# A change to a kernel

A Trainium2 kernel in raw Bass. Each change is traced through the code before it is run; then its result is given, and at the end why.

## The inputs

From the reference program:

~~~python
D_MODEL = 1024
BATCH = 1
SEQ = 128
DEPTH = 2
DEC_BATCH = 1
DEC_SEQ = 1024
PAST_LEN = 256
GRID_W = 64
D_HY = 512
HY_ORDER = 2
HY_EMB = 33
HY_FFN = 64
HY_FAST_DECAY = 0.3
HY_SLOW_DECAY = 1.5
HY_TARGET = 1e-2
AT_HEADS = 4
AT_DH = 64
AT_DV = 2 * AT_DH
D_AT = AT_HEADS * AT_DV
Q_BLOCK = 128
ROPE_BASE = 10000.0
D_PL = 512
POOL_WINDOWS = (2, 4, 8, 16)
POOL_GC = D_PL // 4
N_BRANCH = 3
NORM_EPS = 1e-6
IN_SPLITS = (3 * D_HY, D_HY, AT_HEADS * 2 * AT_DH, AT_HEADS * 2 * AT_DH, AT_HEADS * AT_DV, D_AT, D_PL, D_PL, N_BRANCH * D_MODEL)
D_IN = 3 * D_HY + D_HY + 2 * AT_HEADS * 2 * AT_DH + AT_HEADS * AT_DV + D_AT + 2 * D_PL + N_BRANCH * D_MODEL
kernel_name = "hybrid_hyena_diffattn_pool_dit_step"
F32 = jnp.float32
_drawn_inputs = setup_inputs
def setup_inputs(seed: int = 0) -> dict:
    key = jax.random.key(seed)
    ks = iter(jax.random.split(key, 40))
    def nrm(shape, s):
        return jax.random.normal(next(ks), shape, F32) * s
    D = D_MODEL
    return {
        'x_prompt': nrm((BATCH, SEQ, D), 1.0),
        'x_sample': nrm((DEC_BATCH, DEC_SEQ, D), 1.0),
        'cache_k': nrm((DEC_BATCH, DEPTH, PAST_LEN, AT_HEADS, 2, AT_DH), 1.0),
        'cache_v': nrm((DEC_BATCH, DEPTH, PAST_LEN, AT_HEADS, AT_DV), 1.0),
        'c': nrm((DEC_BATCH, D), 1.0),
        'c_ctx': nrm((D,), 1.0),
        'norm_g': 1.0 + nrm((DEPTH, D), 0.05),
        'w_ada': nrm((DEPTH, D, 3 * D), 0.5 * D ** -0.5),
        'b_ada': nrm((DEPTH, 3 * D), 0.02),
        'w_in': nrm((DEPTH, D, D_IN), D ** -0.5),
        'hy_conv_w': nrm((DEPTH, 3, 3 * D_HY), 0.5),
        'hy_conv_b': nrm((DEPTH, 3 * D_HY), 0.02),
        'hy_f_w1': nrm((DEPTH, HY_EMB, HY_FFN), HY_EMB ** -0.5),
        'hy_f_b1': nrm((DEPTH, HY_FFN), 0.1),
        'hy_f_w2': nrm((DEPTH, HY_FFN, HY_FFN), HY_FFN ** -0.5),
        'hy_f_b2': nrm((DEPTH, HY_FFN), 0.1),
        'hy_f_w3': nrm((DEPTH, HY_FFN, 2 * HY_ORDER * D_HY), HY_FFN ** -0.5),
        'hy_freq': 1.0 + nrm((DEPTH, 2, HY_FFN), 0.1),
        'hy_bias': nrm((DEPTH, HY_ORDER, D_HY), 0.5),
        'q_norm_g': 1.0 + nrm((DEPTH, AT_DH), 0.05),
        'k_norm_g': 1.0 + nrm((DEPTH, AT_DH), 0.05),
        'lam_q': nrm((DEPTH, 2, AT_DH), 0.1),
        'lam_k': nrm((DEPTH, 2, AT_DH), 0.1),
        'subln_g': 1.0 + nrm((DEPTH, AT_DV), 0.05),
        'pool_w': nrm((DEPTH, 4, POOL_GC, POOL_GC), POOL_GC ** -0.5),
        'pool_scale': 1.0 + nrm((DEPTH, D_PL), 0.1),
        'w_hy_o': nrm((DEPTH, D_HY, D), D_HY ** -0.5),
        'w_at_o': nrm((DEPTH, D_AT, D), D_AT ** -0.5),
        'w_pl_o': nrm((DEPTH, D_PL, D), D_PL ** -0.5),
        'w_out': nrm((DEPTH, D, D), D ** -0.5),
    }
def setup_inputs(seed=0):
    import zlib
    import numpy as np
    out = dict(_drawn_inputs(seed))
    spreads = {}
    factors = {'cache_k': 4.847,
     'cache_v': 4.224,
     'hy_conv_b': 31.905,
     'hy_f_w1': 9.304,
     'hy_f_b1': 24.27,
     'hy_f_w2': 9.015,
     'hy_f_b2': 23.571,
     'hy_f_w3': 10.3,
     'hy_freq': 23.27,
     'q_norm_g': 8.0,
     'lam_q': 8.0,
     'lam_k': 8.0,
     'subln_g': 8.0,
     'pool_scale': 3.858}
    for name, (base, spread) in spreads.items():
        noise = np.random.default_rng([zlib.crc32(name.encode()), seed]).standard_normal(out[name].shape)
        drawn = base * np.exp(spread * noise) if base else spread * noise
        out[name] = __import__('jax').numpy.asarray(drawn.astype(out[name].dtype))
    for name, factor in factors.items():
        out[name] = (out[name] * factor).astype(out[name].dtype)
    return out
~~~

## The kernel

This version passes the check below. Parts that the changes do not touch are left out, as marked.

~~~python
import math
from contextlib import ExitStack, contextmanager
import numpy as np
import concourse.bass as bass
from concourse import mybir
ALU = mybir.AluOpType
ACT = mybir.ActivationFunctionType
AX_X = mybir.AxisListType.X
F32 = mybir.dt.float32
F32R = mybir.dt.float32r
P = 128
D_MODEL = 1024
DEPTH = 2
TS = 1024
TP = 128
NT = TS + TP
PAST = 256
KD = D_MODEL // P
BR = 512
CT = BR // P
HEADS = 4
DH = 64
# ... lines 23 to 25 left out
FOLD = TS // 2
NK = FOLD // P
# ... lines 28 to 30 left out
N_BRANCH = 3
# ... lines 32 to 40 left out
N_PAR = _n
# ... lines 42 to 46 left out
class Chain:
    def __init__(self, eng, sem):
        self.eng, self.sem, self.base, self.n = eng, sem, 0, 0
# ... lines 50 to 52 left out
    def settle(self):
        self.eng.wait_ge(self.sem, self.base + self.n)
# ... lines 55 to 60 left out
        self.base, self.n = start + per * i, 0
        yield
        assert self.n == per, (self.n, per)
        self.base, self.n = 0, start + per * count
class Phase:
    def __init__(self, nc, ctx, name):
        self.nc, self.ctx, self.name, self.sems = nc, ctx, name, []
    def sb(self, name, shape, dt=F32):
        return self.ctx.enter_context(self.nc.sbuf_tensor(f"{self.name}_{name}", shape, dt))
# ... lines 70 to 86 left out
def project(pe, outs, wh, wl, xh, xl, kt, ready=None, at=lambda k: k):
    for k in range(kt):
        if ready is not None:
            ready(k)
        for n, (w, x) in enumerate(((wh, xh), (wh, xl), (wl, xh))):
            for out, cols in outs:
# ... lines 93 to 98 stand in the diff
    with ExitStack() as top:
        def keep(name, shape, dt=F32):
            return top.enter_context(nc.sbuf_tensor(name, shape, dt))
        def scratch(name, shape, dt=F32):
            return nc.dram_tensor(name, shape, dt).ap()
        ps = top.enter_context(nc.psum_tensor("ps", [P, 8, 512], F32))
        par = keep("par", [P, N_PAR])
        mod = keep("mod", [P, 24, 2])
        ident = keep("ident", [P, P])
        ones = keep("ones", [P, P])
        def pr(name, rows=P):
            a, b = PARS[name]
            return par[0:rows, a:b]
        x_state = scratch("x_state", [DEPTH + 1, P, KD, NT])
        mix = scratch("mix", [7, CT, P, NT])
        qk = scratch("qk", [2, HEADS, P, NT])
        vrows = scratch("vrows", [9, P, BR])
        gates = scratch("gates", [N_BRANCH * KD, P, NT])
        H_dram = scratch("H_dram", [DEPTH, 2, 8, P, 3, BR])
        Hp_dram = scratch("Hp_dram", [DEPTH, 2, P, 3, BR])
        hinv = scratch("hinv", [DEPTH, 2, P, CT * 2])
        tables = scratch("tables", [32, 2, P, BR])
        split = scratch("split", [TILES_F, 2, P, NK, P])
        with phase(nc, "start") as ph:
            s_in = ph.sem("in")
            with nc.Block() as block:
                @block.sync
                def _(sp):
                    sp.dma_start(ident[:], A["ident"]).then_inc(s_in, 16)
                    sp.dma_start(ones[:], A["ones"]).then_inc(s_in, 16)
                    sp.wait_ge(s_in, 32)
# ... lines 130 to 136 stand in the diff
            fold = aux[:, 0:2 * CT * FOLD].rearrange("p (a c n) -> p a c n", a=2, c=CT)
            with ExitStack() as hctx:
                def sb(name, shape, dt=F32, ctx=hctx):
                    return ctx.enter_context(nc.sbuf_tensor(name, shape, dt))
                hh = sb("hh", [P, KD, NT], F32R)
                hl = sb("hl", [P, KD, NT], F32R)
                fraw = sb("w_raw", [P, KD, P])
                fwh = sb("w_high", [P, 2, KD, P], F32R)
                fwl = sb("w_low", [P, 2, KD, P], F32R)
                with ExitStack() as qctx:
                    craw = sb("craw", [P, PAST // P, 2, 2, DH], ctx=qctx)
# ... lines 148 to 159 stand in the diff
                merged = hctx.enter_context(nc.sbuf_tensor("merged", [P, KD, NT], F32))
# ... lines 161 to 168 stand in the diff
def reduce_and_sin(dve, chain, pre, ang, cyc, bias, freq):
    chain(dve.tensor_scalar(ang.rearrange("p (c n) -> p c n", c=3), pre, bias, freq, ALU.add, ALU.mult))
    chain(dve.tensor_scalar(cyc, ang, 1.0 / (2 * math.pi), ROUNDER, ALU.mult, ALU.add))
    chain(dve.tensor_scalar(cyc, cyc, ROUNDER, None, ALU.subtract))
# ... lines 173 to 179 stand in the diff
    NG = GA + GB
    with phase(nc, "fspec") as ph:
        fpar = ph.sb("fpar", [P, 4])
# ... lines 183 to 187 left out
        both = ph.sb("both", [P, CT, 2, NT])
# ... lines 189 to 191 left out
        fold = ph.sb("fold", [P, 4, FOLD])
# ... lines 193 to 209 left out
        S = {n: ph.sem(n) for n in names}
# ... lines 211 to 240 left out
        with nc.Block() as block:
# ... lines 242 to 373 left out
            def _(pe):
# ... lines 375 to 398 left out
                def turn(n, ct, f):
# ... lines 400 to 408 left out
                    bank = ps[:, 6 + g % 2, :]
# ... lines 410 to 423 left out
                def spectrum(n, s):
# ... lines 425 to 436 left out
                    arr = ((0, 2), (1, 3))[8 <= t < 16][t % 2]
                    rows = rows_of(t)
                    mid_row = t in (0, 2, 16)
                    bank = ps[:, m % 2, :]
# ... lines 441 to 449 left out
                for i in range(NT // P):
                    last = pe.matmul(ps[:, 5, i:i + 1], xs[0][:, i * P:(i + 1) * P], ones[:, 0:1], start=True, stop=True)
# ... lines 452 to 459 left out
                for n in range(NU):
                    for s in range(NS):
# ... lines 462 to 466 left out
                        if n + 1 < NU:
                            if 2 <= s <= 9:
# ... lines 469 to 474 stand in the diff
                dve.memset(xp[:, 1, 0:DEPTH * HY_FFN], 0.0).then_inc(S["w2z"], 1)
                dve.wait_ge(S["net"], 112)
                dve.wait_ge(S["pre"], 1)
                reduce_and_sin(dve, chain, pre, ang, cyc, fpar[:, 0:1], fpar[:, 2:3]).then_inc(S["ang"], 1)
                def modulation(i):
# ... lines 480 to 482 left out
                    for st in range(2):
                        if 2 * i + st:
                            dve.wait_ge(S["ada"], 2 * i + st)
                        dve.tensor_tensor_reduce(waste, araw[:, i % 3], condb[:, st], 1.0, 0.0, ALU.mult, ALU.add,
                                                 modn[:, i, st:st + 1]).then_inc(S["ada"], 1)
# ... lines 488 to 511 left out
                def folds(n, ct, f):
# ... lines 513 to 520 left out
                    if f in (1, 3):
                        dve.tensor_copy(buf[:, 0:1], src[:, (0, FOLD)[f // 2]:(0, FOLD)[f // 2] + 1]).then_inc(S["fold"], 1)
                        dve.tensor_tensor(buf[:, 1:], src[:, near], src[:, far], ALU.add if f == 3 else ALU.subtract
                                          ).then_inc(S["fold"], 1)
# ... lines 525 to 541 left out
                def low_part(n, ct, f):
                    g = group(n, ct, f)
                    dve.wait_ge(S["evh"], g + 1)
                    bank, cols = ps[:, 6 + g % 2, :], slice(ct * P, (ct + 1) * P)
# ... lines 546 to 632 left out
                    pool.tensor_tensor(both[:, ct, 0], t[:, 0], t[:, 1], ALU.add).then_inc(S["both"], 1)
                    pool.tensor_tensor(both[:, ct, 1], t[:, 0], t[:, 1], ALU.subtract).then_inc(S["both"], 1)
# ... lines 635 to 643 left out
            def _(act):
# ... lines 645 to 675 left out
                def high_part(n, ct, f):
                    g = group(n, ct, f)
                    act.wait_ge(S["tr"], g + 1)
                    bank, cols = ps[:, 6 + g % 2, :], slice(ct * P, (ct + 1) * P)
                    if f < 4:
                        if n and ct == 0:
                            act.wait_ge(S["H"], (n - 1) * NS + (NS if f in (1, 3) else 9))
                        nc.scalar.copy(xh[:, f, :, cols], bank.rearrange("p (k c) -> p k c", c=P)).then_inc(S["evh"], 1)
# ... lines 684 to 709 left out
                for n in range(NU):
                    for s in range(NS):
# ... lines 712 to 722 left out
                        if n + 1 < NU:
                            if s == 1:
                                w3_high(n + 1)
                            if s in (4, 6, 8, 10):
# ... lines 727 to 733 stand in the diff
    CACHE_T = PAST // P
    with phase(nc, "qkv") as ph:
        wv = ph.sb("wv", [P, KD, BR])
# ... lines 737 to 750 left out
        sq, by_cos, turned, swapped, rstd = qraw[:, 0], qraw[:, 1], kraw[:, 0], kraw[:, 1], kraw[:, 0]
        cos, sin, rot = low[:, 0], low[:, 1], low[:, 2:4]
        names = ("par", "w0", "w1", "in", "wv", "cos", "sin", "sw", "mean", "root", "spr", "rstd", "fac", "z", "hf", "nhi", "nlo",
                 "hi", "lo", "mm", "ev", "sum", "rt", "rc", "wide", "sp6", "spread", "bycos", "turn", "added", "qr", "st0", "st1",
                 "wvh", "wvl", "vmm", "vev", "vst0", "vst1", "dve", "gains", "lam", "lps", "lexp", "q")
        S = {n: ph.sem(n) for n in names}
# ... lines 757 to 767 left out
        with nc.Block() as block:
            @block.sync
            def _(sp):
                def load_x(k):
                    if k >= 4:
                        sp.wait_ge(S["nlo"], k - 3)
                    sp.dma_start(xk(k), x_state[l, :, k]).then_inc(s_x[k], 16)
                def load_w(t):
# ... lines 776 to 778 left out
                    sp.dma_start(raws[t % 2][:] if t <= NQ else raws[0][:], src).then_inc(s_w[t % 2], 16)
# ... lines 780 to 785 left out
                def store(t):
                    sp.wait_ge(S["qr"], t + 1)
                    sp.dma_start(qk.rearrange("a h p n -> (a h) p n")[t], rot[:, t % 2]).then_inc(s_st[t % 2], 16)
                def store_v(t):
                    sp.wait_ge(S["vev"], t + 1)
                    sp.dma_start(vrows[t], out[:, t % 2]).then_inc(s_vst[t % 2], 16)
                sp.dma_start(par[:], A["par"][l]).then_inc(S["par"], 16)
# ... lines 793 to 814 left out
                sp.dma_start(raws[0][:], A["w_mg"][l, 1]).then_inc(s_w[0], 16)
# ... lines 816 to 821 left out
                for t, dst in enumerate((qraw, kraw)):
                    for c in range(2):
                        for d in range(2):
                            sp.dma_start(dst[d * DH:(d + 1) * DH, c], qk[t, 0][c * DH:(c + 1) * DH, :]).then_inc(S["q"], 16)
                for t in range(CACHE_T):
                    src = A["cache_k"][l, t * P:(t + 1) * P, 0:P].rearrange("p (c n) -> p c n", c=2)
                    for d in range(2):
                        sp.dma_start(craw[:, t, :, d], src).then_inc(S["q"], 16)
                for t in range(2, TT):
                    store_v(t)
                sp.dma_start(O["new_v"][l], out[:, (TT - 1) % 2]).then_inc(s_vst[0], 16)
                sp.wait_ge(s_vst[0], 16 * 6)
                sp.wait_ge(s_vst[1], 16 * 4)
                sp.wait_ge(s_w[0], 16 * 6)
# ... lines 836 to 846 stand in the diff
                        if k == 0:
                            pe.wait_ge(S["hi"], b + 1)
                        for n, (w, x) in enumerate(((fwh, hh), (fwh, hl), (fwl, hh))):
# ... lines 850 to 856 left out
                def queries(t, half):
# ... lines 858 to 861 left out
                    for k in range(half * KD // 2, (half + 1) * KD // 2):
                        for n, (w, x) in enumerate(((fwh, hh), (fwh, hl), (fwl, hh))):
# ... lines 864 to 895 left out
                def spread(t):
                    pe.wait_ge(S["wide"], t + 1)
                    for n in range(TT):
                        if n == 8:
                            pe.wait_ge(S["sp6"], t + 1)
                        last = pe.matmul(ps[:, 6 + (n // 4) % 2, (n % 4) * P:(n % 4 + 1) * P],
                                         wide[:, n * P:(n + 1) * P], ident[:], start=True, stop=True)
# ... lines 903 to 913 left out
                for t in range(2, TT):
                    for half in range(2):
                        value(t, half)
                    if t == 4:
                        pe.wait_ge(S["qr"], NQ)
# ... lines 919 to 924 stand in the diff
                    act.wait_ge(s_w[t % 2], 16 * (t // 2) + 16)
                    if t >= 2:
                        act.wait_ge(S["mm"], t - 1)
                    nc.scalar.copy(fwh[:, t % 2], raws[t % 2][:]).then_inc(S["hi"], 1)
                def modulated(k):
                    act.wait_ge(S["z"], k + 1)
                    for st, cols in streams:
                        nc.scalar.activation(xk(k)[:, cols], xk(k)[:, cols], ACT.Identity, bias=mod[:, k, st:st + 1],
                                             scale=fac[:, k, st:st + 1]).then_inc(S["hf"], 1)
                def rounded(k):
                    act.wait_ge(S["hf"], 2 * k + 2)
                    nc.scalar.copy(hh[:, k], xk(k)).then_inc(S["nhi"], 1)
# ... lines 937 to 1015 left out
            def _(dve):
# ... lines 1017 to 1028 left out
                dve.tensor_copy(gains[:, HEADS:NQ], pr("k_g").to_broadcast([P, HEADS])).then_inc(S["gains"], 1)
                dve.tensor_tensor(lam[0:DH, 0:2], pr("lam_q", DH), pr("lam_k", DH), ALU.mult).then_inc(S["lam"], 1)
# ... lines 1031 to 1035 left out
                def rest(k):
                    dve.wait_ge(S["nhi"], k + 1)
                    dve.tensor_tensor(hl[:, k], xk(k), hh[:, k].bitcast(F32), ALU.subtract).then_inc(S["nlo"], 1)
# ... lines 1039 to 1072 left out
                chain(dve.tensor_tensor(lam[:, 3:4], lam[:, 3:4], lam[:, 2:3], ALU.subtract))
                chain(dve.tensor_tensor(lam[:, 3:4], lam[:, 3:4], pr("lam_init"), ALU.subtract))
PAD = 8
# ... lines 1076 to 1082 stand in the diff
        cw = ph.sb("cw", [P, 12, 4])
        pu = ph.sb("pu", [P, 2, WPL])
        grow = ph.sb("grow", [P, 2, WPL])
# ... lines 1086 to 1091 left out
        names = ("cw", "pw", "w0", "w1", "hi", "lo", "mm", "ev", "zero", "used", "st0", "st1", "sh0", "sh1", "pm", "pmm", "pout",
                 "pst0", "pst1", "y0", "y1", "gated", "zst0", "zst1", "dve",
                 "fold", "cond", "ain0", "ain1", "ada", "bada")
        S = {n: ph.sem(n) for n in names}
        s_w, s_st, s_sh, s_pst = (S["w0"], S["w1"]), (S["st0"], S["st1"]), (S["sh0"], S["sh1"]), (S["pst0"], S["pst1"])
        s_y, s_zst = (S["y0"], S["y1"]), (S["zst0"], S["zst1"])
        raws = (raw0, fraw)
# ... lines 1099 to 1102 left out
        def gated_at(i):
            return mix[(5, 6, 1)[i // CT], i % CT]
# ... lines 1105 to 1108 left out
        with nc.Block() as block:
            @block.sync
            def _(sp):
                def load_w(t):
                    if t >= 3:
                        sp.wait_ge(S["lo"], t - 1)
                    sp.dma_start(raws[t % 2][:], A["w_mix"][l, t]).then_inc(s_w[t % 2], 16)
# ... lines 1116 to 1175 left out
            def _(pe):
# ... lines 1177 to 1203 left out
                for t in range(T_END):
                    proj(t, 0)
                    if 0 <= t - T_PL - 3 < CT:
                        pool_mix_rest(t - T_PL - 3)
# ... lines 1208 to 1213 stand in the diff
                def high(t):
                    if t >= 2:
                        act.wait_ge(s_w[t % 2], 16 * (t // 2))
                        act.wait_ge(S["mm"], t - 1)
                    nc.scalar.copy(fwh[:, t % 2], raws[t % 2][:]).then_inc(S["hi"], 1)
# ... lines 1219 to 1244 left out
                def pool_out(g):
# ... lines 1246 to 1250 left out
                    nc.scalar.activation(pout[:, g % 2, 0:TS].rearrange("p (c n) -> p c n", c=2), ps[:, 6:8, :], ACT.Copy,
                                         scale=pr("pool_scale")[:, g:g + 1]).then_inc(S["pout"], 1)
                def pool_out_rest(g):
                    act.wait_ge(S["pmm"], 2 * g + 2)
                    nc.scalar.activation(pout[:, g % 2, TS:NT], ps[:, 6, 0:TP], ACT.Copy,
                                         scale=pr("pool_scale")[:, g:g + 1]).then_inc(S["pout"], 1)
# ... lines 1257 to 1277 left out
            def _(dve):
# ... lines 1279 to 1315 left out
                for st in range(2):
                    at = mod[:, 2 * KD:3 * KD, st]
                    dve.tensor_tensor(at, at, pr("b_ada")[:, 2 * KD:3 * KD], ALU.add).then_inc(S["bada"], 1)
# ... lines 1319 to 1345 left out
                for i in range(NZ):
                    gated(i)
                    if i == 3:
                        dve.wait_ge(S["used"], T_PL)
# ... lines 1350 to 1356 stand in the diff
        xh = ph.sb("xh", [P, 2, NK, BR], F32R)
        xl = ph.sb("xl", [P, 2, NK, BR], F32R)
        xp = ph.sb("xp", [P, BR])
# ... lines 1360 to 1371 left out
        names = ("small", "dp", "hp", "x", "tr", "evh", "evl", "cp", "sum", "sth", "stl", "mm", "zt", "gp", "zh", "zl", "h0", "h1", "hx", "d0",
                 "d1", "d2", "d3", "ptr", "pxp", "pfwd", "pp", "pz", "pinv", "pev", "evS", "vb", "xv", "T", "odd", "yd", "fold", "ninv")
        S = {n: ph.sem(n) for n in names}
        s_h, s_d = (S["h0"], S["h1"]), (S["d0"], S["d1"], S["d2"], S["d3"])
        KT = (0, 2, 1, 3)
# ... lines 1377 to 1382 left out
        def Y(o):
            return 4 * o
# ... lines 1385 to 1391 left out
        with nc.Block() as block:
            @block.sync
            def _(sp):
                def matrix(o, s):
# ... lines 1396 to 1400 left out
                    for i, dst in enumerate((dh, dl)):
                        sp.dma_start(dst[:, s % 4, 0:n].bitcast(F32), tables[s, i][:, 0:n]).then_inc(s_d[s % 4], 16)
                def spectrum_in(o, p):
                    if 8 * o + p >= 2:
                        sp.wait_ge(S["zt"], 8 * o + p - 1)
                    sp.dma_start(hs[:, p % 2], H_dram[l, o, TILES[p], :, 0:2]).then_inc(s_h[p % 2], 16)
                    if p == 4:
                        sp.dma_start(hx[:], H_dram[l, o, 0, :, 2]).then_inc(S["hx"], 16)
                for o in range(2):
                    for s in range(2):
                        matrix(o, s)
                    if o == 0:
                        sp.dma_start(inv[:], hinv[l].rearrange("o p c -> p o c")).then_inc(S["small"], 16)
# ... lines 1414 to 1422 left out
                    sp.dma_start(hp, Hp_dram[l, o]).then_inc(S["hp"], 16)
# ... lines 1424 to 1434 left out
                    sp.dma_start(x[:], mix[o].rearrange("c p n -> p c n")).then_inc(S["x"], 16)
# ... lines 1436 to 1442 left out
            def _(pe):
                def turn(o, arr):
                    base = (X, Y)[arr](o)
                    if o == 1 and arr == 1:
                        pe.wait_ge(S["odd"], CT)
                    for ct in range(CT):
                        if o == 1:
                            pe.wait_ge(S["fold"], 4 * ct + 4)
                        for i, kt in enumerate(KT):
                            last = pe.transpose(ps[:, base + i, ct * P:(ct + 1) * P], fold[:, arr, ct, kt * P:(kt + 1) * P],
                                                ident[:])
                            if ct == CT - 1:
                                last.then_inc(S["tr"], 1)
                def forward(o, p):
                    i, base = p % 4, 16 * (p // 4)
                    for n, b in enumerate(parts(p)):
                        s = (0 if p < 4 else 12) + 2 * i + n
                        if p < 4:
                            arr, k0, nk = 1 - b, 0, NK
                            if i == 0:
                                pe.wait_ge(S["evl"], 8 * o + 4 * arr + 4)
# ... lines 1464 to 1468 left out
                        else:
                            (arr, k0), nk = star(p, b), NK // 2
# ... lines 1471 to 1483 left out
                def back(o, s, cts, first, last_one):
                    if s < 12:
                        slot, base = 2 * (4 + s - 8) + 1, Y(o)
                        pe.wait_ge(S["zl"], 16 * o + 2 * (s - 8) + 1)
                    elif s < 24:
                        slot, base = 2 * (s - 20), Y(o)
                        pe.wait_ge(S["zl"], 16 * o + 8 + 2 * (s - 20) + 1)
                    elif s < 28:
                        slot, base = 2 * (4 + s - 24), X(o)
                    else:
                        slot, base = 2 * (s - 28) + 1, X(o)
# ... lines 1495 to 1502 left out
                for o in range(2):
# ... lines 1504 to 1535 left out
                        back(o, s, every, s == 24, False).then_inc(S["mm"], 1)
                    pe.wait_ge(S["zl"], 16 * o + 16)
                    for ct in range(CT):
# ... lines 1539 to 1544 stand in the diff
                    base = (X, Y)[arr](o)
                    for i, kt in enumerate(KT):
                        act.wait_ge(S["tr"], 8 * o + 4 * arr + 4)
                        if kt < 2:
                            nc.scalar.copy(fold[:, arr, kt, :], ps[:, base + i, :]).then_inc(S["cp"], 1)
                        nc.scalar.copy(xh[:, arr, kt, :], ps[:, base + i, :]).then_inc(S["evh"], 1)
# ... lines 1551 to 1554 left out
                def star_high(o):
                    act.wait_ge(S["mm"], NB * o + 8)
                    act.wait_ge(S["sum"], 8 * o + 8)
                    for arr, k in ((0, 0), (0, 1), (1, 2), (1, 3), (0, 2), (0, 3), (1, 0), (1, 1)):
                        nc.scalar.copy(xh[:, arr, k, :], fold[:, arr, k, :]).then_inc(S["sth"], 1)
                for o in range(2):
# ... lines 1561 to 1577 left out
                    for ct in range(CT):
                        nc.scalar.mul(fold[:, 0, ct, :], ps[:, Y(o) + ct, :], inv[:, o, 2 * ct:2 * ct + 1]
                                      ).then_inc(S["evS"], 1)
# ... lines 1581 to 1589 left out
            def _(dve):
# ... lines 1591 to 1595 left out
                def turned_low(o, arr):
                    base = (X, Y)[arr](o)
# ... lines 1598 to 1601 left out
                def stars(o, arr):
                    base = (X, Y)[arr](o)
# ... lines 1604 to 1643 left out
                for o in range(2):
# ... lines 1645 to 1673 left out
                    for ct in range(CT):
                        dve.wait_ge(S["evS"], CT * o + ct + 1)
# ... lines 1676 to 1685 left out
                    for ct in range(CT):
                        dve.wait_ge(S["T"], CT * o + ct + 1)
                        bank = ps[:, X(o) + ct, :]
                        dve.scalar_tensor_tensor(out=odd[:, ct, 0:FOLD], in0=bank, scalar=inv[:, o, 2 * ct:2 * ct + 1],
                                                 in1=x[:, ct, 0:FOLD], op0=ALU.mult, op1=ALU.mult)
                        dve.scalar_tensor_tensor(out=odd[:, ct, FOLD:TS], in0=bank[:, ::-1],
# ... lines 1692 to 1695 left out
                        if o == 0:
                            dve.wait_ge(S["yd"], ct + 1)
                            halves(dve, fold[:, :, ct], v[:, ct], S["fold"])
def halves(dve, dst, src, sem):
    Q = FOLD // 2
# ... lines 1701 to 1707 stand in the diff
    KT, VT = KEYS // P, NKEY // P
    G = 2
    UNITS = [(u, u * P, 0, KEYS) for u in range(QT)] + [(QT, TS, KEYS, TP)]
# ... lines 1711 to 1714 left out
    with phase(nc, "attn") as ph:
        vraw = kraw[:].rearrange("p c n -> p (c n)")[:, 0:VT * P].rearrange("p (t n) -> p t n", n=P)
# ... lines 1717 to 1721 left out
        wh = ph.sb("wh", [P, 3, KT, P], F32R)
        wl = ph.sb("wl", [P, 3, KT, P], F32R)
# ... lines 1724 to 1739 left out
        S = {n: ph.sem(n) for n in names}
# ... lines 1741 to 1769 left out
        with nc.Block() as block:
# ... lines 1771 to 1840 left out
            def _(pe):
# ... lines 1842 to 1926 left out
                def sums(h, g):
# ... lines 1928 to 1944 left out
                def body(h, last):
# ... lines 1946 to 1987 left out
                    sums(h, NPV - 2)
# ... lines 1989 to 1993 left out
                    sums(h, NPV - 1)
                    gate(h, c, 0)
                    spread(h, NPV - 1)
# ... lines 1997 to 2002 stand in the diff
                    act.dma_start(fraw[:], A["w_mg"][l, t]).then_inc(S["fw"], 16)
                def gate_high(t, b):
                    act.wait_ge(S["fw"], 16 * t + 16)
                    nc.scalar.copy(fwh[:, b], fraw[:]).then_inc(S["fhi"], 1)
# ... lines 2007 to 2017 left out
                def split_keys(h):
                    act.wait_ge(S["q"], NLOAD * h + 16)
                    act.wait_ge(S["s"], NX * h + 1)
                    nc.scalar.copy(kh[:, :, 0:TS], kraw[:, :, 0:TS]).then_inc(S["kh"], 1)
                    nc.scalar.copy(kh[:, :, KEYS:NKEY], kraw[:, :, TS:NT]).then_inc(S["kh"], 1)
# ... lines 2023 to 2035 left out
                def high(h, u, f):
# ... lines 2037 to 2040 left out
                    nc.scalar.copy(weights(wh, u, at, cnt),
                                   ps[:, T_BANK, 0:cnt * P].rearrange("p (k c) -> p k c", c=P)
                                   ).then_inc(S["wh"], 1)
# ... lines 2044 to 2121 left out
            def _(dve):
                chain = Chain(dve, S["dve"])
                dve.sem_inc(S["wl"], 1)
# ... lines 2125 to 2133 left out
                def split(h):
# ... lines 2135 to 2167 left out
                def low(h, u, f):
                    dve.wait_ge(S["wh"], f_all * h + F_OF[u] + f + 1)
                    at, cnt = fills[u][f]
                    dve.tensor_tensor(weights(wl, u, at, cnt),
                                      ps[:, T_BANK, 0:cnt * P].rearrange("p (k c) -> p k c", c=P),
                                      weights(wh, u, at, cnt).bitcast(F32), ALU.subtract
                                      ).then_inc(S["wl"], 1)
# ... lines 2175 to 2186 left out
                def body(h):
                    split(h)
# ... lines 2189 to 2192 left out
                    for u in range(1, NU):
# ... lines 2194 to 2197 left out
                        low(h, u - 1, 0)
                        maximum(h, u, 1)
                        low(h, u - 1, 1)
# ... lines 2201 to 2203 left out
                        low(h, u - 1, 2)
                    scale(h, NPV - 3)
                    low(h, NU - 1, 0)
                    means(h, NPV - 2)
                    scale(h, NPV - 2)
                    means(h, NPV - 1)
                    scale(h, NPV - 1)
# ... lines 2211 to 2217 stand in the diff
        wh = ph.sb("wh", [P, 2, CT, P], F32R)
        wl = ph.sb("wl", [P, 2, CT, P], F32R)
        yin = ph.sb("yin", [P, 2, NT])
        gate = ph.sb("gate", [P, 2, NT])
        names = ("w0", "w1", "hi", "lo", "z", "y0", "y1", "yh", "yl", "g0", "g1", "p", "t", "wo", "woh", "wol", "mh", "ml")
        S = {n: ph.sem(n) for n in names}
# ... lines 2224 to 2232 left out
        with nc.Block() as block:
            @block.sync
            def _(sp):
                def load_w(i):
                    if i >= 2:
                        sp.wait_ge(S["lo"], i - 1)
                    sp.dma_start(raw[:, i % 2], A["w_o"][l, i // KD, i % KD]).then_inc(s_w[i % 2], 16)
                def load_gate(i):
# ... lines 2241 to 2244 left out
                    sp.dma_start(gate[:, i % 2], gates[i]).then_inc(s_g[i % 2], 16)
                def load_y(q):
                    if q >= CT + 2:
                        sp.wait_ge(S["yl"], q - 1)
                    sp.dma_start(yin[:, q % 2], mix[4 + q // CT, q % CT]).then_inc(s_y[q % 2], 16)
# ... lines 2250 to 2256 left out
                for i in range(2, NP):
                    if i + 1 < NP:
                        load_w(i + 1)
                    if i == 2 * KD:
                        sp.dma_start(wo[:], A["w_out"][l, 0:2].rearrange("t p k c -> p t k c")).then_inc(S["wo"], 16)
# ... lines 2262 to 2267 left out
            def _(pe):
                def product(i, ks):
# ... lines 2270 to 2274 left out
                    for k in ks:
# ... lines 2276 to 2278 left out
                        for n, (w, x) in enumerate(((wh, hh), (wh, hl), (wl, hh))):
                            if k == 0 and n == 2:
                                pe.wait_ge(S["lo"], i + 1)
                            for dst, cols in chunks(banks(b)):
                                last = pe.matmul(dst, w[:, b, k, :], x[:, q, cols], start=(k == 0 and n == 0),
# ... lines 2284 to 2294 stand in the diff
                    act.wait_ge(s_w[i % 2], 16 * (i // 2) + 16)
                    if i >= 2:
                        act.wait_ge(S["z"], i - 1)
                    nc.scalar.copy(wh[:, i % 2], raw[:, i % 2]).then_inc(S["hi"], 1)
                def y_high(q):
# ... lines 2300 to 2303 left out
                    nc.scalar.copy(hh[:, block_of(q)], y_of(q)).then_inc(S["yh"], 1)
# ... lines 2305 to 2310 left out
                for i in range(NP):
# ... lines 2312 to 2317 left out
                    if 0 <= m < CT:
                        act.wait_ge(S["t"], KD + m + 1)
                        act.wait_ge(S["z"], 2 * KD)
                        nc.scalar.copy(hh[:, CT + m], merged[:, m]).then_inc(S["mh"], 1)
                        if m < 2:
                            if m == 0:
                                act.wait_ge(S["wo"], 16)
                            nc.scalar.copy(woh[:, m], wo[:, m]).then_inc(S["woh"], 1)
            @block.gpsimd
            def _(pool):
# ... lines 2328 to 2331 left out
                for m in range(2):
                    pool.wait_ge(S["woh"], m + 1)
                    pool.tensor_tensor(wol[:, m], wo[:, m], woh[:, m].bitcast(F32), ALU.subtract).then_inc(S["wol"], 1)
            @block.vector
            def _(dve):
                def y_low(q):
                    dve.wait_ge(S["yh"], q + 1)
                    dve.tensor_tensor(hl[:, block_of(q)], y_of(q), hh[:, block_of(q)].bitcast(F32), ALU.subtract
# ... lines 2340 to 2342 left out
                for i in range(NP):
# ... lines 2344 to 2346 left out
                    dst = merged[:, m] if i < KD else gate[:, b]
# ... lines 2348 to 2350 left out
                    if i >= KD:
                        dve.wait_ge(S["p"], i + 1)
                        dve.tensor_tensor(merged[:, m], merged[:, m], gate[:, b], ALU.add).then_inc(S["t"], 1)
                    q = (i // KD + 1) * CT + m - 2
                    if 2 <= m < 2 + CT and q < N_BRANCH * CT:
                        y_low(q)
                    c = i - 2 * KD - 2
                    if 0 <= c < CT:
# ... lines 2359 to 2365 stand in the diff
        sq = ph.sb("sq", [P, 2, NT])
        acc = ph.sb("acc", [P, NT])
        gcol = ph.sb("gcol", [P, KD, 2])
        names = ("w0", "w1", "x0", "x1", "st0", "st1", "mh", "ml", "hi", "lo", "mm", "gc", "xo", "sq", "acc", "ssm")
        S = {n: ph.sem(n) for n in names}
# ... lines 2371 to 2375 left out
        with nc.Block() as block:
            @block.sync
            def _(sp):
                def load(m):
                    b = m % 2
                    if m >= 2:
                        if m >= 4:
                            sp.wait_ge(S["lo"], m - 3)
                        sp.dma_start(raw[:, b], A["w_out"][l, m]).then_inc(s_w[b], 16)
                        sp.wait_ge(s_st[b], 32 * (m // 2))
                        sp.wait_ge(S["sq"], m - 1)
                    sp.dma_start(x[:, b], x_state[l, :, m, :]).then_inc(s_x[b], 16)
# ... lines 2388 to 2400 left out
            def _(act):
                def high(m):
# ... lines 2403 to 2405 left out
                    nc.scalar.copy(wh[:, b], raw[:, b]).then_inc(S["hi"], 1)
# ... lines 2407 to 2411 left out
                for k in range(CT, KD):
                    nc.scalar.copy(mh[:, place(k)], merged[:, k]).then_inc(S["mh"], 1)
# ... lines 2414 to 2418 left out
            def _(pool):
                def low(m):
                    b = m % 2
                    pool.wait_ge(S["hi"], m - 1)
                    pool.tensor_tensor(wl[:, b], raw[:, b], wh[:, b].bitcast(F32), ALU.subtract).then_inc(S["lo"], 1)
# ... lines 2424 to 2432 left out
            def _(pe):
                def product(m):
# ... lines 2435 to 2438 left out
                    ready = (lambda k: pe.wait_ge(S["ml"], k - CT + 1) if k >= CT else None) if m == 0 else None
                    project(pe, chunks(ps[:, 3 * b:3 * b + 3, :]), wh[:, b], wl[:, b], mh, ml, KD, ready, place
# ... lines 2441 to 2444 left out
                for n in range(TT):
                    pe.matmul(ps[:, 6, n:n + 1], acc[:, n * P:(n + 1) * P], ones[:, 0:1], start=True, stop=True)
                pe.wait_ge(S["sq"], KD)
                for n in range(TT):
# ... lines 2449 to 2454 stand in the diff
                for k in range(CT, KD):
                    dve.wait_ge(S["mh"], k - CT + 1)
                    dve.tensor_tensor(ml[:, place(k)], merged[:, k], mh[:, place(k)].bitcast(F32), ALU.subtract
                                      ).then_inc(S["ml"], 1)
                dve.wait_ge(S["gc"], 1)
                for m in range(KD):
# ... lines 2461 to 2463 left out
                    bank = ps[:, 3 * b:3 * b + 3, :]
                    three = x[:, b, :].rearrange("p (c n) -> p c n", c=3)
                    cut = TS - 2 * CH
                    for part, st in ((slice(0, cut), 1), (slice(cut, CH), 0)):
                        dve.scalar_tensor_tensor(out=three[:, 2, part], in0=bank[:, 2, part], scalar=g[:, st:st + 1],
                                                 in1=three[:, 2, part], op0=ALU.mult, op1=ALU.add)
                    dve.scalar_tensor_tensor(out=three[:, 0:2], in0=bank[:, 0:2, 0:CH], scalar=g[:, 1:2],
                                             in1=three[:, 0:2], op0=ALU.mult, op1=ALU.add).then_inc(S["xo"], 1)
                dve.wait_ge(S["ssm"], 1)
                dve.tensor_copy(sums[:], ps[:, 6, 0:TT]).then_inc(S["ssm"], 1)
                dve.wait_ge(S["ssm"], 2)
                dve.tensor_tensor(sums[:], sums[:], ps[:, 6, TT:2 * TT], ALU.add)
# ... lines 2476 to 2566 left out
def lay_out(I):
    w_in = I["w_in"]
    cols = lambda a, b: _tiles(w_in[:, :, a:b])
    A = {}
# ... lines 2571 to 2591 left out
    par = np.zeros((DEPTH, P, N_PAR), np.float32)
# ... lines 2593 to 2612 left out
def kernel(**inputs):
# ... lines 2614 to 2617 left out
    A = {n: nc.dram_tensor(f"in_{n}", a.shape, F32, kind="ExternalInput").ap() for n, a in arrays.items()}
    shapes = {"y": (P, KD, NT), "new_k": (DEPTH, TP, BR), "new_v": (DEPTH, TP, BR)}
    O = {n: nc.dram_tensor(f"out_{n}", s, F32, kind="ExternalOutput").ap() for n, s in shapes.items()}
# ... lines 2621 to 2625 left out
~~~

## The check

Each version is built for the chip and then run in the instruction-level simulator with its race detector on. The run must end, and the outputs must be finite and agree with the reference within bounds. A version can fail by a data race, a semaphore race, a deadlock, NaN or inf, wrong values, a read of memory that it has not written, or a refusal by the build. The simulator fills memory that was never written with NaN and refuses most reads of bytes that still belong to an earlier tile.

## Change 1, to the kernel above

~~~diff
--- before.py
+++ after.py
@@ -93,6 +93,9 @@
                 last = pe.matmul(out, w[:, k, :], x[:, at(k), cols], start=(k == 0 and n == 0),
                                  stop=(k == kt - 1 and n == 2))
     return last
+def hold_clock(pe, bank, still, count):
+    for _ in range(count):
+        pe.matmul(bank[:, 0:P], still[:], still[:], start=True, stop=True)
 def chunks(ps):
     return [(ps[:, c, 0:CH], slice(c * CH, (c + 1) * CH)) for c in range(3)]
 def build(nc, A, O):
@@ -130,7 +133,7 @@
         modn = keep("modn", [P, 2 * KD, 2])
         cond_kept = scratch("cond_kept", [P, 2, D_MODEL])
         sums = keep("sums", [P, NT // P])
-        filters(nc, A, ps, modn, cond_kept, ident, ones, sums, x_state, H_dram, Hp_dram, hinv, split)
+        filters(nc, A, ps, ident, modn, cond_kept, ident, ones, sums, x_state, H_dram, Hp_dram, hinv, split)
         with nc.Fori(0, DEPTH) as l, nc.sbuf_tensor("low", [P, CT, NT], F32) as low, \
                 nc.sbuf_tensor("aux", [P, 4 * WHY], F32) as aux:
             qraw, kraw = (aux[:, 2 * i * NT:2 * (i + 1) * NT].rearrange("p (c n) -> p c n", c=2) for i in range(2))
@@ -148,12 +151,12 @@
                     lam = sb("lam", [P, 4], ctx=qctx)
                     gain = sb("gain", [P, 1], ctx=qctx)
                     with nc.sbuf_tensor("w_raw1", [P, KD, P], F32) as raw1:
-                        keys_values(nc, A, O, l, ps, par, pr, modn, mod, ident, ones, sums, x_state, hh, hl, low, qraw, kraw,
+                        keys_values(nc, A, O, l, ps, ident, par, pr, modn, mod, ident, ones, sums, x_state, hh, hl, low, qraw, kraw,
                                     craw, (fraw, raw1), fwh, fwl, lam, gain, qk, vrows)
-                    attention(nc, A, O, l, ps, pr, ident, ones, qk, vrows, mix, hh, hl, low, qraw, kraw, craw, fraw, fwh,
+                    attention(nc, A, O, l, ps, ident, pr, ident, ones, qk, vrows, mix, hh, hl, low, qraw, kraw, craw, fraw, fwh,
                               fwl, lam, gain, gates, tables)
-                mixers_in(nc, A, l, ps, pr, mod, modn, cond_kept, hh, hl, low, aux, fold, fraw, fwh, fwl, mix)
-            long_conv(nc, A, l, ps, ident, low, fold, mix, H_dram, Hp_dram, hinv, tables)
+                mixers_in(nc, A, l, ps, ident, pr, mod, modn, cond_kept, hh, hl, low, aux, fold, fraw, fwh, fwl, mix)
+            long_conv(nc, A, l, ps, ident, ident, low, fold, mix, H_dram, Hp_dram, hinv, tables)
             with ExitStack() as hctx:
                 hh = hctx.enter_context(nc.sbuf_tensor("hh2", [P, KD, NT], F32R))
                 hl = hctx.enter_context(nc.sbuf_tensor("hl2", [P, KD, NT], F32R))
@@ -161,8 +164,8 @@
                 wo = hctx.enter_context(nc.sbuf_tensor("w_out_raw", [P, 2, KD, P], F32))
                 woh = hctx.enter_context(nc.sbuf_tensor("w_out_high", [P, 2, KD, P], F32R))
                 wol = hctx.enter_context(nc.sbuf_tensor("w_out_low", [P, 2, KD, P], F32R))
-                branches_out(nc, A, l, ps, low, hh, hl, mix, merged, wo, woh, wol, gates)
-                output(nc, A, O, l, ps, mod, merged, hh, hl, wo, woh, wol, ones, sums, x_state)
+                branches_out(nc, A, l, ps, ident, low, hh, hl, mix, merged, wo, woh, wol, gates)
+                output(nc, A, O, l, ps, ident, mod, merged, hh, hl, wo, woh, wol, ones, sums, x_state)
 UNITS_F = 2 * DEPTH
 TILES_F = 17
 F_ORDER = tuple(range(8)) + (16,) + tuple(range(8, 16))
@@ -173,7 +176,7 @@
     for part in (TWO_PI_A, TWO_PI_B, TWO_PI_C):
         chain(dve.scalar_tensor_tensor(out=ang, in0=cyc, scalar=-part, in1=ang, op0=ALU.mult, op1=ALU.add))
     return dve.tensor_scalar(ang, ang, PI_IN, -PI_IN, ALU.min, ALU.max)
-def filters(nc, A, ps, modn, cond_kept, ident, ones, sums, x_state, H_dram, Hp_dram, hinv, split):
+def filters(nc, A, ps, still, modn, cond_kept, ident, ones, sums, x_state, H_dram, Hp_dram, hinv, split):
     NU, NS = UNITS_F, TILES_F
     NA = 2 * KD
     GA, GB = 3 * CT, 2 * CT
@@ -469,6 +472,7 @@
                                 hidden_to_taps(n + 1, (s - 2) // 2, s % 2)
                             for ct, f in even_groups(s):
                                 turn(n + 1, ct, f)
+                hold_clock(pe, ps[:, 5, :], still, 11)
             @block.vector
             def _(dve):
                 chain = Chain(dve, S["dve"])
@@ -727,7 +731,7 @@
                                 absolute(n + 1, (s - 4) // 2)
                             for ct, f in even_groups(s):
                                 high_part(n + 1, ct, f)
-def keys_values(nc, A, O, l, ps, par, pr, modn, mod, ident, ones, sums, x_state, hh, hl, low, qraw, kraw, craw, raws,
+def keys_values(nc, A, O, l, ps, still, par, pr, modn, mod, ident, ones, sums, x_state, hh, hl, low, qraw, kraw, craw, raws,
                 fwh, fwl, lam, gain, qk, vrows):
     TT = NT // P
     NQ = 2 * HEADS
@@ -836,11 +840,13 @@
                 sp.wait_ge(S["q"], 16 * (8 + 2 * CACHE_T))
             @block.tensor
             def _(pe):
+                hold_clock(pe, ps[:, 7, :], still, 8)
                 pe.wait_ge(S["root"], 1)
                 for n in range(TT):
                     last = pe.matmul(ps[:, n // 3, (n % 3) * P:(n % 3 + 1) * P], root[:, n:n + 1].to_broadcast([P, P]),
                                      ident[:], start=True, stop=True)
                 last.then_inc(S["spr"], 1)
+                hold_clock(pe, ps[:, 7, :], still, 28)
                 for k in range(KD):
                     pe.wait_ge(S["nlo"], k + 1)
                     for b in range(2):
@@ -919,6 +925,7 @@
                         pe.wait_ge(S["lam"], 1)
                         pe.matmul(ps[:, 7, 0:2], ones[0:DH, :], lam[0:DH, 0:2], start=True, stop=True
                                   ).then_inc(S["lps"], 1)
+                hold_clock(pe, ps[:, 5, :], still, 14)
             @block.scalar
             def _(act):
                 def high(t):
@@ -1076,7 +1083,7 @@
 WPL = TS + TP + 3 * PAD
 WHY = NT + 4
 T_PL, T_Z, T_END = 12, 16, 28
-def mixers_in(nc, A, l, ps, pr, mod, modn, cond_kept, hh, hl, v, aux, fold, fraw, fwh, fwl, mix):
+def mixers_in(nc, A, l, ps, still, pr, mod, modn, cond_kept, hh, hl, v, aux, fold, fraw, fwh, fwl, mix):
     with phase(nc, "mixin") as ph:
         raw0 = ph.sb("raw0", [P, KD, P])
         u, conv = (aux[:, 2 * i * WHY:2 * (i + 1) * WHY].rearrange("p (b n) -> p b n", b=2) for i in range(2))
@@ -1208,6 +1215,7 @@
                     proj(t, 1)
                     if 0 <= t - T_PL - 2 < CT:
                         pool_mix(t - T_PL - 2)
+                hold_clock(pe, ps[:, 7, :], still, 22)
             @block.scalar
             def _(act):
                 act.sem_inc(S["hi"], 1)
@@ -1350,7 +1358,7 @@
                         for b in range(2):
                             dve.wait_ge(s_st[b], 32 * CT)
                         halves(dve, fold, v[:], S["fold"])
-def long_conv(nc, A, l, ps, ident, v, fold, mix, H_dram, Hp_dram, hinv, tables):
+def long_conv(nc, A, l, ps, still, ident, v, fold, mix, H_dram, Hp_dram, hinv, tables):
     NS, NB, Q = 32, 28, FOLD // 2
     with phase(nc, "conv") as ph:
         x = ph.sb("x", [P, CT, NT])
@@ -1539,6 +1547,7 @@
                         for s in range(28, NS):
                             last = back(o, s, (ct,), False, s == NS - 1)
                         last.then_inc(S["T"], 1)
+                hold_clock(pe, ps[:, 0, :], still, 10)
             @block.scalar
             def _(act):
                 def turned_high(o, arr):
@@ -1701,7 +1710,7 @@
     for arr, op in enumerate((ALU.add, ALU.subtract)):
         dve.tensor_tensor(dst[:, arr, ..., 0:Q], src[..., 0:Q], src[..., TS - 1:TS - 1 - Q:-1], op).then_inc(sem, 1)
         dve.tensor_tensor(dst[:, arr, ..., Q:FOLD], src[..., FOLD - 1:Q - 1:-1], src[..., FOLD:FOLD + Q], op).then_inc(sem, 1)
-def attention(nc, A, O, l, ps, pr, ident, ones, qk, vrows, mix, hh, hl, low, qraw, kraw, craw, fraw, fwh, fwl,
+def attention(nc, A, O, l, ps, still, pr, ident, ones, qk, vrows, mix, hh, hl, low, qraw, kraw, craw, fraw, fwh, fwl,
               lam, gain, gates, tables):
     NKEY = KEYS + TP
     CACHE_T = PAST // P
@@ -1997,6 +2006,7 @@
                     gate(h, c, 1)
                 with pe.Fori(0, HEADS) as h:
                     body(h, False)
+                hold_clock(pe, ps[:, 3, :], still, 9)
             @block.scalar
             def _(act):
                 def load_gate(t):
@@ -2211,7 +2221,7 @@
                 with dve.Fori(0, HEADS) as h:
                     with chain.loop(h, HEADS, per=3 * NU):
                         body(h)
-def branches_out(nc, A, l, ps, v, hh, hl, mix, merged, wo, woh, wol, gates):
+def branches_out(nc, A, l, ps, still, v, hh, hl, mix, merged, wo, woh, wol, gates):
     NP = N_BRANCH * KD
     with phase(nc, "branch") as ph:
         raw = ph.sb("raw", [P, 2, CT, P])
@@ -2284,11 +2294,13 @@
                                                  stop=(k == CT - 1 and n == 2))
                     if ks[-1] == CT - 1:
                         last.then_inc(S["z"], 1)
+                hold_clock(pe, ps[:, 7, :], still, 13)
                 for k in range(CT):
                     for i in range(2):
                         product(i, (k,))
                 for i in range(2, NP):
                     product(i, range(CT))
+                hold_clock(pe, ps[:, 7, :], still, 11)
             @block.scalar
             def _(act):
                 def high(i):
@@ -2359,7 +2371,7 @@
                         dve.wait_ge(S["mh"], c + 1)
                         dve.tensor_tensor(hl[:, CT + c], merged[:, c], hh[:, CT + c].bitcast(F32), ALU.subtract
                                           ).then_inc(S["ml"], 1)
-def output(nc, A, O, l, ps, mod, merged, mh, ml, raw, wh, wl, ones, sums, x_state):
+def output(nc, A, O, l, ps, still, mod, merged, mh, ml, raw, wh, wl, ones, sums, x_state):
     TT = NT // P
     with phase(nc, "out") as ph:
         x = ph.sb("x", [P, 2, NT])
@@ -2449,6 +2461,7 @@
                     last = pe.matmul(ps[:, 6, TT + n:TT + n + 1], squared(KD - 1)[:, n * P:(n + 1) * P], ones[:, 0:1],
                                      start=True, stop=True)
                 last.then_inc(S["ssm"], 1)
+                hold_clock(pe, ps[:, 7, :], still, 5)
             @block.vector
             def _(dve):
                 dve.tensor_scalar(gcol[:], mod[:, 2 * KD:3 * KD, :], 0.5, None, ALU.mult).then_inc(S["gc"], 1)
~~~

### Trace

**Step 1. Hunks in order.**
- New helper `hold_clock(pe, bank, still, count)`: `count` matmuls into `bank[:, 0:P]`, `still` as both operands, no wait and no increment.
- Calls and signatures of `filters`, `keys_values`, `attention`, `mixers_in`, `long_conv`, `branches_out`, `output`: gain `ident` as `still`.
- `filters` PE tail: bank 5, 11 times.
- `keys_values`: bank 7, 8 times at the head; bank 7, 28 times after `spr`; bank 5, 14 times at the tail.
- `mixers_in` tail: bank 7, 22 times.
- `long_conv` tail: bank 0, 10 times.
- `attention` tail, after the `Fori`: bank 3, 9 times.
- `branches_out`: bank 7, 13 times before the products and 11 after.
- `output` tail: bank 7, 5 times.

**Step 2. Arguments.** Does any call shift a positional argument? `filters(nc, A, ps, ident, modn, ...)` meets `(nc, A, ps, still, modn, ...)`. `keys_values` has `ps, ident, par`, against `ps, still, par`. `attention` has `ps, ident, pr, ident` against `ps, still, pr, ident`. `mixers_in`, `branches_out` and `output` place it after `ps` in both. `long_conv` passes `ident, ident` for `still, ident`. All line up.

**Step 3. Operand legality.** `ident` is `[P, P]` F32, kept for the whole kernel and loaded in the "start" phase, where `sp.wait_ge(s_in, 32)` covers both loads. The output is 128 partitions by 128 fp32, 512 bytes in one bank. `start=True` clears the written-bits of the bank, which matters only if another group is open there. Each call sits between closed groups in program order on PE. The operands are legal.

**Step 4. `filters`, bank 5.** The printed use of bank 5 is `ps[:, 5, i:i + 1]`, before the unit loop, with 4 units of 17 tiles after it. Is the last reader of bank 5 ordered before the tail? The remaining uses and waits are in left-out lines, so this place stays undecided.

**Step 5. `keys_values`, bank 7.** The head writes bank 7 before `root`. The `spr` matmuls use `n // 3` for n = 0..8, banks 0 to 2, so the reads of them do not meet bank 7. The printed uses of bank 7 come later: `spread`, banks 6 and 7, and `lam` at t = 4. PE itself writes these after the holds, and matmuls start and complete in program order. No printed reader uses bank 7 between. At the tail the choice is bank 5, which avoids the `lam` result in bank 7. At t = 4, `pe.wait_ge(S["qr"], NQ)` puts all eight query tiles behind PE. The bank that `value` uses is in left-out lines.

**Step 6. `mixers_in`, bank 7.** `pool_out` reads `ps[:, 6:8, :]`. The last `pool_mix` is at t = 12 + 2 + 3 = 17, and the last `pool_mix_rest(3)` at t = 18, into bank 6, which the same ACT instruction read together with bank 7. The loop runs on to t = 27. The wait that protects bank 6 at t = 18 would protect bank 7 as well, but it is in a left-out line.

**Step 7. `long_conv`, bank 0.** Which tile occupies bank 0 at the tail? `Y(o)` returns `4 * o`, so for o = 1 Y takes banks 4 to 7. `turn` writes `ps[:, base + i, ...]` for i = 0..3 with base from X or Y. X therefore needs four banks too. The two arrays are both held for a given o, with eight banks in all, so X(1) is 0 and X takes banks 0 to 3. The definition of X is not printed, but no other four banks are free.

The last PE lines for o = 1 are `pe.wait_ge(S["zl"], 16 * o + 16)`, i.e. 32, then for each ct `back(o, s, (ct,), ...)` for s = 28..31 and `last.then_inc(S["T"], 1)`. With s ≥ 28, `back` selects `X(o)`. Thus:
- ct = 0: bank 0 is finished, T becomes 5.
- ct = 1: bank 1, T becomes 6.
- ct = 3: bank 3, T becomes 8.
- then `hold_clock(pe, ps[:, 0, :], still, 10)` writes bank 0, columns 0 to 127.

**Step 8. The reader of bank 0.** DVE executes `dve.wait_ge(S["T"], CT * o + ct + 1)`, i.e. T ≥ 5 for ct = 0. It then reads `bank = ps[:, X(o) + ct, :]` in two `scalar_tensor_tensor` instructions, the second through `bank[:, ::-1]`. Both cover columns 0 to 127. This data is the convolution result, needed for `odd`.

Does anything hold PE until these reads end? T orders PE before DVE, not the reverse. The `odd` wait in `turn` is under `o == 1 and arr == 1` and concerns o = 0's reads, before o = 1's Y is filled. `zl` at 32 concerns the products that feed `back`, before T = 5. No wait stands between the last `then_inc(S["T"], 1)` and the hold. The waits of `back` in lines 1495 to 1502 are not shown; the printed ones are on `zl`, for its inputs. A DVE read of ct = 0's result would need to be waited on during ct = 1..3, and the old code had no reason for it, since PE wrote bank 0 no more in that phase.

**Step 9. Is elapsed time an order?** PE has three channel tiles of four matrices between bank 0's completion and the hold, so DVE may well be done in practice. That is duration and not a semaphore. The Trainium skill's PSUM page says a TensorE write and a VectorE read of one bank and quadrant at once is a collision with no arbitration, and must be guarded by a semaphore per bank. If DVE runs late, the hold also overwrites columns 0 to 127 with identity before they are read. The pair is unordered.

**Step 10. Remaining places.** `attention`, bank 3: its last readers are in left-out lines. `branches_out`: the `banks(b)` definition is hidden; bank 7 is outside two sets of three, if it follows `output`'s form. `output`: products use `3 * b` to `3 * b + 2`, banks 0 to 5, and sums use bank 6. DVE reads `ps[:, 6, 0:TT]` while the hold writes bank 7, so the two are disjoint.

**Step 11. Weighing.** The holds add no semaphore, so a deadlock or semaphore race has no source. Operands are legal and `ident` is written. The strongest fault is in `long_conv`: PE rewrites bank 0 with no wait on DVE's last read of it. The forecast is a race report on PSUM bank 0, with the left-out waits of `back` and the tails of `filters` and `attention` as the uncertainty.

Verdict before the run: it fails with a data race (chance of passing: 14 in 100).

### Result

The version failed with a data race.

~~~text
PsumBankConflict: PSUM bank conflict (core 0): PE WRITE(ps) and the earlier DVE READ(ps) both use PSUM bank 0, partitions 0-31, and nothing orders them: the earlier instruction is DVE instruction #1296 and engine PE is only synchronized with DVE instructions through #1278.
Prior Instruction I-13047 : DVE TensorScalarPtr out=[dt.float32@conv_prod_set+512:[[4096, 128], [1, 512]]] in=[dt.float32@ps_set+511:[[4096, 128], [-1, 512]], dt.float32@conv_ninv_set+8:[[16, 128], [1, 1]], dt.float32@conv_x_set+512:[[4608, 128], [1, 512]]] op0=AluOpType.mult reverse0=False op1=AluOpType.mult reverse1=False apply_transpose=False is_tensor_scalar_addr=False is_scalar_tensor_tensor=True is_tensor_tensor_scan=False negate_second_output=False  update:S[conv_odd]++1
Current Instruction I-12437 :  PE Matmult out=[dt.float32@ps_set:[[4096, 128], [1, 128]]] in=[dt.float32@ident_set:[[128, 128], [1, 128]], dt.float32@ident_set:[[128, 128], [1, 128]]] start_tensor_calc=True stop_tensor_calc=True tile_size=(128, 128) tile_position=(0, 0) 
~~~

## Trying a fix

Steps 7 to 9 found this. DVE #1296 reads bank 0 backwards for `o == 1`, `ct == 0` and increments `odd`; PE, synchronized only through #1278, writes columns 0 to 127. The hold needs `odd` at `CT + 1`, that read's increment. No other printed hold shows this slip.

~~~diff
--- before.py
+++ after.py
@@ -1548,4 +1548,5 @@
                             last = back(o, s, (ct,), False, s == NS - 1)
                         last.then_inc(S["T"], 1)
+                pe.wait_ge(S["odd"], CT + 1)
                 hold_clock(pe, ps[:, 0, :], still, 10)
             @block.scalar
~~~

`turn` already takes `CT` increments of `odd` for `o == 0`, so the fifth belongs to `ct == 0` of `o == 1`, after both reads of bank 0. DVE needs only earlier work of PE to reach it, so no cycle forms; later increments follow the counted ones on DVE. The main risk is a second conflict in `branches_out` or `output`; the `banks(b)` lines of `branches_out` are left out but likely spare bank 7. Chance of passing: 87 in 100.

The patched version passed the check.

The run confirms that waiting for `odd` at `CT + 1` closes the reported conflict; the patched version was not run on a chip. The patch cures the fault. It keeps all ten holds in bank 0 and gives up their overlap with DVE's two reads for `ct == 0`. That the fifth increment belongs to that tile rests on the message and on the `CT` wait in `turn`, as the incrementing line is left out.

## Why change 1 failed

The rule that decides the case is the one in the message and on the Trainium skill's PSUM page: a TensorE write and a VectorE read of one bank and quadrant need a semaphore between them, in the direction in which they are to run. Before the change no such wait was needed here, because PE wrote bank 0 no more in that phase. A chip is exposed to a collision, or to a late read of identity values, if the two meet in time (not run).

The trace in hindsight. The forecast was right. Step 8 decided it: `T` runs from PE to DVE, with nothing printed coming back before the hold. Step 7 inferred X(1) = 0 by elimination because X is not printed, and the message confirms bank 0 for that read. Step 8 also rested on the left-out waits of `back`, and the message settles that none covers the read. Steps 4, 5, 6 and 10 left details of the holds in banks 5, 7 and 3 open. The repair changes none of them and the patched version passed, so the simulator found no conflict there; the chip was not run.

To carry over. When a matmul whose result nobody wants is added at the end of a PE stream, find the last ScalarE access and the last VectorE access, read or write, of its target PSUM bank, and for each a PE wait that is met only after that access has ended, by its own increment or by one ordered after it. A semaphore that PE itself raises for the reader does not order the new matmul after the read.
